# A change to a kernel

A Trainium2 kernel in Tile. Each change is traced through the code before it is run; then its result is given, and at the end why.

## The inputs

From the reference program:

~~~python
D_MODEL = 1024
BATCH = 1
SEQ = 256
DEPTH = 2
N_A = DEPTH // 2
N_B = DEPTH - N_A
CONV_WIDTH = 31
N_HEADS = 8
HEAD_DIM = 64
V_DIM = 2 * HEAD_DIM
QK_WIDTH = 2 * N_HEADS * HEAD_DIM
V_WIDTH = N_HEADS * V_DIM
N_BUCKETS = 32
MAX_DISTANCE = 128
Q_BLOCK = 128
N_EXPERTS = 16
N_GROUPS = 4
EXPERTS_PER_GROUP = N_EXPERTS // N_GROUPS
TOP_K = 2
D_EXPERT = 512
ALPHA = (2.0 * DEPTH) ** 0.25
BETA = (8.0 * DEPTH) ** -0.25
LN_EPS = 1e-5
DEPTH_2 = 1
N_META = 16
SSD_HEAD_DIM = 64
SSD_INNER = D_MODEL
SSD_HEADS = SSD_INNER // SSD_HEAD_DIM
SSD_GROUPS = 2
SSD_STATE = 128
SSD_CONV = 4
CHUNK = 128
SB_HEAD_DIM = 64
SB_WIDTH = D_MODEL
SB_HEADS = SB_WIDTH // SB_HEAD_DIM
MIX_WIDTH = SSD_INNER + SB_WIDTH
D_FF = 256 * ((8 * D_MODEL // 3 + 255) // 256)
FFN_CONV = 3
EPS = 1e-6
XBC_WIDTH = SSD_INNER + 2 * SSD_GROUPS * SSD_STATE
OFF_Z = 0
OFF_XBC = OFF_Z + SSD_INNER
OFF_DT = OFF_XBC + XBC_WIDTH
OFF_Q = OFF_DT + SSD_HEADS
OFF_K = OFF_Q + SB_WIDTH
OFF_V = OFF_K + SB_WIDTH
def setup_inputs(seed=0):
    out = dict(first_inputs(seed))
    for name, value in second_inputs(seed + 1).items():
        if name != "x":
            out[name + "_2"] = value
    return out
def setup_inputs(seed=0):
    import zlib
    import numpy as np
    out = dict(_drawn_inputs(seed))
    spreads = {}
    factors = {'b_subln_g': 2.852, 'ssd_conv_b_2': 6.832, 'ffn_conv_b_2': 8.0}
    for name, (base, spread) in spreads.items():
        noise = np.random.default_rng([zlib.crc32(name.encode()), seed]).standard_normal(out[name].shape)
        drawn = base * np.exp(spread * noise) if base else spread * noise
        out[name] = __import__('jax').numpy.asarray(drawn.astype(out[name].dtype))
    for name, factor in factors.items():
        out[name] = (out[name] * factor).astype(out[name].dtype)
    return out
~~~

## The kernel

This version passes the check below. Parts that the changes do not touch are left out, as marked.

~~~python
import math
from contextlib import ExitStack
import ml_dtypes
import numpy as np
import concourse.bass as bass
import concourse.tile as tile
from concourse import mybir
F32 = mybir.dt.float32
FR = mybir.dt.float32r
BF16 = mybir.dt.bfloat16
I32 = mybir.dt.int32
AF = mybir.ActivationFunctionType
ALU = mybir.AluOpType
AX = mybir.AxisListType
P = 128
D = 1024
KT = D // P
T = 256
TB = T // P
DEPTH = 2
CW = 31
NH = 8
N_BUCKETS = 32
MAX_DISTANCE = 128
NE = 16
NG = 4
EG = 4
DE = 512
CAP = 64
ALPHA = (2.0 * DEPTH) ** 0.25
LN_EPS = 1e-5
LAMBDA_INIT = 0.8 - 0.6 * math.exp(-0.3 * 1)
NMETA = 16
L = NMETA + T
SH = 16
EPS = 1e-6
DFF = 2816
FT = DFF // P
XT = 12
NEG = -1e30
RING2 = 16
RING3 = (4, 8)
RING4 = 8
W = dict(start=20, a=16, l0=16, lg=9, pos=(5, 8), f0=22, f1=22, l1=18, mix=20)
CONV_PE = (5, 6, 7)
TAPS = 4
# ... lines 47 to 53 stand in the diff
COLS = {
    "a": [("b_pw1", 16), ("w_dw", KT * CW), ("b_dw", KT), ("a_g", KT), ("a_b", KT)],
    "m": [("subln_g", 1), ("mix_g0", KT), ("mix_b0", KT), ("ffn_g0", KT), ("ffn_b0", KT), ("mix_g1", KT), ("mix_b1", KT),
          ("router_w", KT * NE)],
    "e": [("fin_g", KT), ("fin_b", KT), ("mix_pre", KT), ("cw", XT * 4), ("cb", XT), ("ssd_g", KT), ("sb_g", KT), ("mix_post", KT),
          ("ffn_pre", KT), ("fw", FT * 3), ("fb", FT), ("ssd_d", KT), ("w_dt", KT * 16)],
}
COL_AT = {}
for _g, _c in COLS.items():
    _n = 0
    for _name, _w in _c:
        COL_AT[_name] = (_g, _n)
        _n += _w
ROWS = [("b_pw2", D), ("mix_g0", D), ("mix_b0", D), ("ffn_g0", D), ("ffn_b0", D), ("mix_g1", D), ("mix_b1", D),
        ("ffn_post", D), ("router_b", NE), ("dt_bias", 16), ("a_log", 16), ("lam", 256)]
ROW_AT = {}
_n = 0
for _name, _w in ROWS:
    ROW_AT[_name] = (_n, _w)
    _n += _w
NROW = _n
def shape_constants():
    i = np.arange(P)
    tie = np.where(np.arange(4)[None, :] < np.arange(4)[:, None], 0.0, np.finfo(np.float32).tiny)
    last = np.ones((P, 3))
    last[:112, 2] = 0.0
    return {
        "m": {"ident": np.eye(P), "iota": np.broadcast_to(1 + np.arange(CAP), (P, CAP)), "tie": np.broadcast_to(tie.reshape(1, 16), (P, 16))},
        "mb": {"before": i[:, None] < i[None, :], "ones_b": np.ones((P, P))},
        "e": {"tri": i[:, None] <= i[None, :], "mean": np.full((P, P), 1.0 / D), "ntri": -(i[:, None] >= i[None, :]).astype(np.float32),
              "ones": np.ones((P, P)), "nones": -np.ones((P, P)), "last": last},
        "eb": {"ident_b": np.eye(P), "mgt": np.where(i[:, None] > i[None, :], NEG, 0.0), "mge": np.where(i[:, None] >= i[None, :], NEG, 0.0),
               "mge_last": np.where((i[:, None] >= i[None, 112:]) | (i[:, None] < 112), NEG, 0.0)},
    }
def bucket_onehot():
    m = np.arange(384)
    rel = 255 - m
    n = np.maximum(rel, 0)
    nf = np.maximum(n, 1).astype(np.float32)
    me = N_BUCKETS // 2
    large = me + (np.log(nf / np.float32(me)) / np.float32(math.log(MAX_DISTANCE / me)) * np.float32(N_BUCKETS - me)).astype(np.int32)
    large = np.minimum(large, N_BUCKETS - 1)
    b = np.where(n < me, n, large)
    oh = (b[None, :] == np.arange(N_BUCKETS)[:, None]) & (rel >= 0)[None, :]
    neg = np.where(rel >= 0, 0.0, NEG)[None, :]
    out = np.zeros((N_BUCKETS + 1, 384), np.float32)
    out[:N_BUCKETS] = oh
    out[N_BUCKETS:] = neg
    return out
CST, CST_AT = {}, {}
for _g, _c in shape_constants().items():
    _n = 0
    for _name, _v in _c.items():
        CST_AT[_name] = (_g, _n, _v.shape[1])
        _n += _v.shape[1]
    CST[_g] = np.concatenate([np.asarray(_v, np.float32) for _v in _c.values()], 1).astype(ml_dtypes.bfloat16 if _g.endswith("b") else np.float32)
def feat(v):
    v = np.asarray(v)
    return v.reshape(-1, P).T
def pack(I):
    g = {k: np.asarray(v) for k, v in I.items()}
    a = {}
    x = g["x"][0]
    a["x"] = x
    a["xT"] = x.T.reshape(KT, P, T).transpose(1, 0, 2)
    c = {}
    c["b_pw1"] = feat(g["a_b_pw1"][0])
    c["w_dw"] = g["a_w_dw"][0].T.reshape(KT, P, CW).transpose(1, 0, 2).reshape(P, -1)
    c["b_dw"] = feat(g["a_b_dw"][0])
    c["a_g"] = feat(g["a_ln_g"][0])
    c["a_b"] = feat(g["a_ln_b"][0])
# ... lines 125 to 142 left out
    c["router_w"] = g["router_w"].reshape(KT, P, NE).transpose(1, 0, 2).reshape(P, -1)
    w_in = g["w_in_2"][0]
    c["w_dt"] = w_in[:, 2560:2576].reshape(KT, P, 16).transpose(1, 0, 2).reshape(P, -1)
    for k, v in COLS.items():
        a[f"cols_{k}"] = np.concatenate([c[n] for n, _ in v], 1)
# ... lines 148 to 151 left out
    a["rows"] = np.concatenate([r[n] for n, _ in ROWS])[None]
# ... lines 153 to 171 left out
    for l in range(DEPTH):
        us = []
        for p in range(NE // 2):
# ... lines 175 to 195 left out
class Net:
    LAG = LAGS[0]
    def __init__(self, tc, I, out, dbg=None):
        self.tc = tc
        self.nc = tc.nc
        self.I = I
# ... lines 202 to 205 left out
        self.live = []
# ... lines 207 to 211 left out
        self.held = {}
# ... lines 213 to 218 left out
        self.held[name] = pool.tile(list(src.shape), BF16 if name[-1] == "b" else F32, name=name)
        dma(self.held[name], src)
    def col(self, name, j=0, n=1):
        g, at = COL_AT[name]
        return self.held[f"cols_{g}"][:, at + j:at + j + n]
    def cst(self, name):
        g, at, n = CST_AT[name]
        return self.held[f"cst_{g}"][:, at:at + n]
    def row(self, name, pool, tag, late=False):
        at, n = ROW_AT[name]
# ... lines 229 to 235 left out
        return self.ps.tile([P, 512], F32, tag="ps", name=name)
    def pool(self, ctx, name, bufs, side="right", **k):
        return ctx.enter_context(self.tc.tile_pool(name=name, bufs=bufs, side=side, reuse_waits="tile", **k))
# ... lines 239 to 260 left out
    def issue(self, ring):
# ... lines 262 to 264 left out
        t = self.rings[ring].tile([P, 1024], F32, tag="unit", name=f"u_{nm}_{i}_{s}")
# ... lines 266 to 270 left out
    def open_ring(self, ctx, ring, n):
        self.flush()
# ... lines 273 to 276 left out
    def flush(self, lag=0):
        while len(self.used) > lag:
            r = self.used.pop(0)
            if r in self.rings and self.issued < len(self.plan) and self.retire.get(r, self.plan[self.issued][0]) == self.plan[self.issued][0]:
                self.issue(r)
    def half(self, nm, i, s):
        if not self.live:
            self.flush()
# ... lines 285 to 287 left out
        self.flush(self.LAG)
# ... lines 289 to 291 left out
    def after(self, ins, prev):
        self.tc.add_manual_dep(ins.ins, prev.ins.name, mybir.DependencyInfo(mybir.DependencyClass.NoSync, mybir.DependencyReason.DATA), reason="order")
        return ins
    def preload(self, table):
        a = self.nc.scalar
        i = a.preload_act_table_set(table) if isinstance(table, str) else a.preload_act_table(table)
        self.tc.keep_in_program_order(i)
    def warm(self, n):
        pw = self.bank("warm")
        for _ in range(n):
            m = self.nc.tensor.matmul(pw, self.warm_b, self.warm_b[:, 0:1].to_broadcast([P, 512]), start=True, stop=True)
# ... lines 303 to 317 left out
        mm(ps, lh, rh, start=first, stop=False)
        mm(ps, lh, rl, start=False, stop=False)
        mm(ps, ll, rh, start=False, stop=last)
    def rsqrt(self, v, shape, name):
# ... lines 322 to 324 left out
        yi = y.bitcast(I32)
        nc.vector.tensor_scalar(yi, v.bitcast(I32), 1, None, op0=ALU.arith_shift_right)
        nc.vector.tensor_scalar(yi, yi, -1, 0x5F3759DF, op0=ALU.mult, op1=ALU.add)
        for _ in range(3):
# ... lines 329 to 332 left out
    def rsqrt_wide(self, pm, y, n, name):
# ... lines 334 to 336 left out
        if name == "mix":
            nc.scalar.activation(y, pm, AF.Ln, bias=self.eps)
        nc.vector.tensor_scalar(v, pm, EPS, None, op0=ALU.add)
        if name != "mix":
# ... lines 341 to 355 left out
    def normalize(self, src, dst, name, table=None):
# ... lines 357 to 366 left out
        if table:
            self.preload(table)
# ... lines 369 to 388 left out
    def build(self, phases="ABCDE"):
        tc, nc = self.tc, self.nc
        self.order(phases)
        with ExitStack() as ctx:
# ... lines 393 to 399 left out
            self.preload(AF.Sigmoid)
            self.warm(W["start"])
# ... lines 402 to 422 left out
            self.flush()
            c3.close()
            self.warm(W["f0"])
            self.normalize(src, xs, "f0")
# ... lines 427 to 434 left out
            self.flush()
# ... lines 436 to 440 left out
            if "E" in phases:
                self.warm(W["f1"])
                self.normalize(src, xs, "f1")
# ... lines 444 to 446 left out
    def inject(self, name):
        xs = [self.act.tile([P, D], F32, tag=f"xacc{tb}", name=f"inj_{name}{tb}") for tb in range(TB)]
# ... lines 449 to 466 left out
    def rel_bias(self, pool):
# ... lines 468 to 477 left out
        nc.scalar.dma_start(self.vecd, vec.unsqueeze(1).to_broadcast([NH, P, 384]))
# ... lines 479 to 486 left out
    def phase_a(self, late, early, c3):
# ... lines 488 to 513 left out
        def diags():
            n = 0
            for i in range(NPE):
                for k in range(0, CW, TAPS):
                    t = e4.tile([P, 2, TAPS, P], FR, tag="dg", name=f"dg{i}_{k}")
                    at, m = i * CW + k, min(TAPS, CW - k)
                    for s, w in enumerate((wch.bitcast(F32), wcl)):
# ... lines 521 to 525 left out
                        else:
                            nc.gpsimd.tensor_tensor(t[:, s, :m], self.ident.unsqueeze(1).to_broadcast([P, m, P]),
                                                    w[:, at:at + m].unsqueeze(2).to_broadcast([P, m, P]), ALU.mult)
# ... lines 529 to 540 left out
        res = [self.act.tile([P, D], F32, tag=f"xacc{tb}", name=f"res{tb}") for tb in range(TB)]
# ... lines 542 to 574 left out
        self.preload("natural_log_exp_and_others")
# ... lines 576 to 582 left out
        self.warm(W["a"])
        self.normalize(halves, n, "a", AF.Silu)
# ... lines 585 to 587 left out
        sh = a.tile([P, KT, T], FR, tag="ah", name="sh")
        sl = a.tile([P, KT, T], FR, tag="al", name="sl")
        def evac(j, pt):
            s = a2.tile([P, T], F32, tag="sil", name=f"sil{j}")
            nc.scalar.activation(s, pt, AF.Silu, bias=self.col("a_b", j), scale=self.col("a_g", j))
            nc.vector.tensor_copy(sh[:, j], s)
            nc.vector.tensor_tensor(sl[:, j], s, sh[:, j].bitcast(F32), ALU.subtract)
        self.to_fm(n, evac, "s")
        for tb in range(TB):
            self.tc.keep_in_program_order(nc.vector.scalar_tensor_tensor(res[tb], res[tb], ALPHA, bp2, op0=ALU.mult, op1=ALU.add))
        self.preload("natural_log_exp_and_others")
        self.proj_q("pw2", range(4), sh, sl, lo=nc.gpsimd, done= lambda tb, nh, pp: nc.vector.tensor_tensor(
            res[tb][:, nh * 512:(nh + 1) * 512], pp, res[tb][:, nh * 512:(nh + 1) * 512], ALU.add))
        self.rows[0] = self.mix_rows(0)
        self.warm(W["l0"])
        self.norm_rows(res, "l0", AF.Sigmoid)
        late.close()
        self.open_ring(c3, "ring4", RING4)
        return res
    def proj_q(self, nm, units, ah, al, done, pp=None, lo=None):
        pp = pp or [[self.bank(f"{nm}_{tb}{nh}") for nh in range(2)] for tb in range(TB)]
        k0 = 0
        for u in units:
            w = self.unit(nm, u)
            hl = {}
            steps = [(kk, tb, nh) for kk in range(2) for tb in range(TB) for nh in range(2)]
            if u == KT // 2 - 1:
                steps.sort(key=lambda x: x[1:])
            for kk, tb, nh in steps:
                if kk not in hl:
                    hl[kk] = self.split_half(w, kk, lo=lo if not k0 else None)
                    k0 += 1
                wh, wl = hl[kk]
                k = 2 * u + kk
                s = slice(nh * 512, nh * 512 + 512)
                t = slice(tb * P, tb * P + P)
                self.mm3(pp[tb][nh], ah[:, k, t], al[:, k, t], wh[:, s], wl[:, s], k == 0, k == KT - 1)
                if k == KT - 1:
                    done(tb, nh, pp[tb][nh])
        return pp
    def mix_rows(self, l, late=True):
        return [self.row(f"mix_{c}{l}", self.yy, t, late) for c, t in (("g", "yh"), ("b", "yl"))]
    def moe(self, l, n, gname, bname, last_rings, rows):
        nc = self.nc
        with ExitStack() as ctx:
            b1 = self.pool(ctx, f"mb1_{l}", 1)
            b2 = self.pool(ctx, f"mb2_{l}", 2)
            self.LAG = LAGS[1]
            self.retire = {r: f"moe{l}" for r in last_rings}
            xacc = n
            x1 = [self.act.tile([P, D], F32, tag=f"x{tb}", name=f"x1_{l}{tb}") for tb in range(TB)]
            g_row, b_row = rows
            half = b1.tile([P, KT // 2, T], F32, tag="xe", name=f"x1T{l}")
            x1T = [half[:, 0:2], half[:, 2:4]] + [b1.tile([P, 2, T], F32, tag=t, name=f"x1T{l}{t}") for t in ("S", "sT")]
            def evac(j, pt):
                d = x1T[j // 2][:, j % 2]
                if j // 2 % 2 == 0:
                    nc.vector.tensor_scalar(d, pt, self.col(gname, j), self.col(bname, j), op0=ALU.mult, op1=ALU.add)
                else:
                    nc.scalar.activation(d, pt, AF.Identity, bias=self.col(bname, j), scale=self.col(gname, j))
            self.to_fm(n, evac, f"x1T{l}")
            lg = self.bank(f"lg{l}")
            affT = b1.tile([NE, T], F32, tag="h", name=f"affT{l}")
            rw = self.col("router_w", 0, KT * NE).rearrange("p (k e) -> p k e", k=KT)
            for k in range(KT):
                nc.tensor.matmul(lg[:NE, :T], rw[:, k], x1T[k // 2][:, k % 2], start=k == 0, stop=k == KT - 1)
            nc.scalar.activation(affT, lg[:NE, :T], AF.Sigmoid)
            pa = self.bank(f"aff{l}")
            for tb in range(TB):
                nc.tensor.transpose(pa[:, tb * NE:(tb + 1) * NE], affT[:, tb * P:(tb + 1) * P], self.ident[:NE, :NE])
            aff = pa[:, :TB * NE].rearrange("p (t e) -> p t e", t=TB)
            self.warm(W["lg"])
            for tb, eng in enumerate((nc.vector, nc.gpsimd)):
# ... lines 661 to 668 stand in the diff
                st = sts[:, p % 2]
                for tb in range(TB):
                    nc.vector.tensor_tensor(st[:, tb], self.cst("iota").unsqueeze(1).to_broadcast([P, 2, CAP]),
                                            posm[:, tb, 2 * p:2 * p + 2].unsqueeze(2).to_broadcast([P, 2, CAP]), ALU.is_equal)
                return st
            def gather(p, st):
                xe = b1.tile([P, KT, P], F32, tag="xe", name=f"xe{l}{p}")
                for h in range(2):
                    px = self.bank(f"px{l}{p}{h}").rearrange("p (k s) -> p k s", k=4)
                    for k in range(4):
                        c = slice((4 * h + k) * P, (4 * h + k + 1) * P)
                        for tb in range(TB):
                            nc.tensor.matmul(px[:, k], x1[tb][:, c], st[:, tb].rearrange("p e s -> p (e s)"), start=tb == 0, stop=tb == TB - 1)
                    if h:
                        nc.scalar.activation(xe[:, 4 * h:4 * h + 4], px, AF.Copy)
                    else:
                        nc.vector.tensor_copy(xe[:, 4 * h:4 * h + 4], px)
                return xe
            def slots(p, st):
                pt = self.bank(f"pst{l}{p}")
                sT = sTs[:, p % 2]
                gc = b2.tile([P, 1], F32, tag="gc", name=f"gc{l}{p}")
                for tb in range(TB):
                    nc.tensor.transpose(pt[:, tb * P:(tb + 1) * P], st[:, tb].rearrange("p e s -> p (e s)"), self.ident)
                for e in range(2):
                    for tb in range(TB):
                        nc.tensor.matmul(pt[64 * e:64 * e + 64, TB * P:TB * P + 1], st[:, tb, e], gates[:, tb, 2 * p + e:2 * p + e + 1], start=tb == 0, stop=tb == TB - 1)
                nc.vector.tensor_copy(sT, pt[:, :TB * P].rearrange("p (t s) -> p t s", t=TB))
                nc.vector.tensor_copy(gc, pt[:, TB * P:TB * P + 1])
                return sT, gc
            def col2(ps, a, b, ra, rb, first, last):
                nc.tensor.matmul(ps[0:64], a, ra, start=first, stop=last)
                self.upped = nc.tensor.matmul(ps[64:128], b, rb, start=first, stop=last)
            def two_halves(i, s, k):
                return [self.half(f"moe{l}", i + e, s).rearrange("p (k n) -> p k n", k=k) for e in range(2)]
            def up(p, q, xe, name):
                ps = self.bank(f"{name}{l}{p}")
                for h in range(2):
                    for s in range(2):
                        wa, wb = two_halves(12 * p + 4 * q + 2 * h, s, 2)
                        for kk in range(2):
                            k = 4 * h + 2 * s + kk
                            col2(ps, xe[:, k, 0:64], xe[:, k, 64:128], wa[:, kk], wb[:, kk], k == 0, k == KT - 1)
                return ps
            def combine(yh, yl, sT, p, last=None, tbs=range(TB)):
                pin = (lambda ins: self.after(ins, self.upped)) if last and p < 7 else lambda ins: None
                for tb in tbs:
                    for nh in range(2):
                        pc = last[tb][nh] if last else self.bank(f"pc{l}{p}{tb}{nh}")
                        s = slice(nh * 512, nh * 512 + 512)
                        pin(nc.tensor.matmul(pc, sT[:, tb], yh[:, s], start=not last, stop=False))
                        pin(nc.tensor.matmul(pc, sT[:, tb], yl[:, s], start=False, stop=not last or p == 7))
# ... lines 721 to 728 stand in the diff
            def split(tb, high, low, eng):
                xh, xl = [self.act.tile([P, D], FR, tag=t, name=f"x{c}_{l}{tb}") for c, t in (("h", high), ("l", low))]
                nc.scalar.activation(xh, xacc[tb], AF.Copy)
                eng.tensor_tensor(xl, xacc[tb], xh.bitcast(F32), ALU.subtract)
                return xh, xl
            def residual(tb, xh, xl):
                for nh in range(2):
                    s = slice(nh * 512, (nh + 1) * 512)
                    nc.tensor.matmul(sums[tb][nh], identr, xh[:, s], start=True, stop=False)
                    nc.tensor.matmul(sums[tb][nh], identr, xl[:, s], start=False, stop=False)
            for p in range(8):
                if p == 7:
                    parts = split(0, "x0", "x1", nc.gpsimd)
                pg = up(p, 0, xe, "pg")
                if p == 7:
                    sums = [[self.bank(f"sum{l}{tb}{nh}") for nh in range(2)] for tb in range(TB)]
                    residual(0, *parts)
                    parts = split(1, "xacc0", "x0", nc.vector)
                pu = up(p, 1, xe, "pu")
                if p == 7:
                    residual(1, *parts)
                h = b1.tile([P, DE], F32, tag="h", name=f"h{l}{p}")
                nc.scalar.activation(h, pg, AF.Silu)
                if p == 7:
                    self.preload("natural_log_exp_and_others")
                nc.vector.tensor_tensor(h, h, pu, ALU.mult)
# ... lines 755 to 766 stand in the diff
                    combine(*prev, sums, [0])
                pt = self.bank(f"pht{l}{p}").rearrange("p (k s) -> p k s", k=4)
                for k in range(4):
                    nc.tensor.transpose(pt[:, k], h[:, k * P:(k + 1) * P], self.ident)
                hT = b1.tile([P, 4, P], F32, tag="h", name=f"hT{l}{p}")
                nc.scalar.activation(hT[:, 0:2], pt[:, 0:2], AF.Copy)
                nc.vector.tensor_copy(hT[:, 2:4], pt[:, 2:4])
                if prev:
                    combine(*prev, sums, [1] if sums else range(TB))
                py = [self.bank(f"py{l}{p}{nh}") for nh in range(2)]
                for hh in range(2):
                    for kk in range(2):
                        wa, wb = two_halves(12 * p + 8 + 2 * hh, kk, 1)
                        k = 2 * hh + kk
                        for nh in range(2):
                            s = slice(nh * 512, nh * 512 + 512)
                            col2(py[nh], hT[:, k, 0:64], hT[:, k, 64:128], wa[:, 0, s], wb[:, 0, s], k == 0, k == 3)
                yh = self.yy.tile([P, D], FR, tag="yh", name=f"yh{l}{p}")
                yl = self.yy.tile([P, D], FR, tag="yl", name=f"yl{l}{p}")
                for nh in range(2):
                    s = slice(nh * 512, nh * 512 + 512)
                    nc.scalar.activation(yh[:, s], py[nh], AF.Copy, scale=gc)
                    nc.vector.scalar_tensor_tensor(yl[:, s], py[nh], gc, yh[:, s].bitcast(F32), op0=ALU.mult, op1=ALU.subtract)
                prev = (yh, yl, sT, p)
            combine(*prev, sums)
            if f"y{2 * l + 1}0" in self.dbg:
                for tb in range(TB):
                    t = self.act.tile([P, D], F32, tag=f"xacc{tb}", name=f"d_{l}{tb}")
                    for nh in range(2):
                        nc.vector.tensor_copy(t[:, nh * 512:(nh + 1) * 512], sums[tb][nh])
                    self.dump(f"y{2 * l + 1}{tb}", t)
        self.LAG = LAGS[0]
        return [self.act.tile([P, D], F32, tag=f"xacc{tb}", name=f"y_{l}{tb}") for tb in range(TB)], sums
    def rank(self, pool, v, n, name):
        nc = self.nc
        g = v.shape[1]
        vi = v.unsqueeze(2).to_broadcast([P, g, n, n])
        vj = v.unsqueeze(3).to_broadcast([P, g, n, n])
        tie = self.cst("tie").rearrange("p (j i) -> p j i", j=4)[:, :n, :n].unsqueeze(1).to_broadcast([P, g, n, n])
        d = pool.tile([P, g, n, n], F32, tag="h", name=f"rkd_{name}")
        nc.vector.tensor_tensor(d, vi, vj, ALU.subtract)
        nc.vector.tensor_tensor(d, d, tie, ALU.is_ge)
        rk = pool.tile([P, g, n], F32, tag=f"rk{g}", name=f"rk_{name}")
        nc.vector.tensor_reduce(rk, d, AX.X, ALU.add)
        return rk
    def route(self, l, b1, aff):
        nc = self.nc
        t1 = lambda name, shape, dt=F32, tag=None: b1.tile(shape, dt, tag=tag or name, name=f"{name}{l}")
        sel = t1("sel", [P, TB * NG, EG])
        nc.vector.tensor_tensor(sel.rearrange("p (t g) e -> p t (g e)", t=TB), aff, self.rbias.unsqueeze(1).to_broadcast([P, TB, NE]), ALU.add)
        rk = self.rank(b1, sel, EG, f"e{l}")
        top = t1("top", [P, TB * NG, EG])
        nc.vector.scalar_tensor_tensor(sel, rk, 1.5, sel, op0=ALU.is_lt, op1=ALU.mult)
        gs = t1("gs", [P, TB, NG])
        nc.vector.tensor_reduce(gs.rearrange("p t g -> p (t g)"), sel, AX.X, ALU.add)
        nc.vector.tensor_scalar(top, rk, 1.5, None, op0=ALU.is_lt)
        rg = self.rank(b1, gs, NG, f"g{l}")
        mask = t1("mask", [P, TB, NE], tag="sel")
        maskb = t1("maskb", [P, TB, NE], BF16)
        for m in (maskb, mask):
            nc.vector.scalar_tensor_tensor(m.rearrange("p t (g e) -> p (t g) e", g=NG), rg.rearrange("p t g -> p (t g)").unsqueeze(2).to_broadcast([P, TB * NG, EG]),
                                           0.5, top, op0=ALU.is_lt, op1=ALU.mult)
        pp = self.bank(f"pos{l}")
        nc.tensor.matmul(pp[:, 0:16], self.cst("before"), maskb[:, 0], start=True, stop=True)
        nc.tensor.matmul(pp[:, 16:32], self.cst("ones_b"), maskb[:, 0], start=True, stop=False)
# ... lines 832 to 837 stand in the diff
        def weights():
            gsum = t1("gsum", [P, TB])
            gates = t1("gates", [P, TB, NE])
            nc.vector.tensor_tensor(gates, aff, mask, ALU.mult)
            nc.vector.tensor_reduce(gsum, gates, AX.X, ALU.add)
            nc.vector.reciprocal(gsum, gsum)
# ... lines 844 to 856 stand in the diff
            w = self.yy.tile([P, D], F32, tag="yl", name="ovw")[:, :512]
            nc.sync.dma_start(w, units[bass.ds(p * 12 + i, 1), :, kk * 512:(kk + 1) * 512].rearrange("o p n -> p (o n)"))
# ... lines 859 to 864 stand in the diff
                    pt = self.bank("ovt").rearrange("p (k s) -> p k s", k=4)
                    for k in range(4):
                        nc.tensor.transpose(pt[:, k], x1[tb][:, (4 * h + k) * P:(4 * h + k + 1) * P], self.ident)
                    nc.vector.tensor_copy(xT[:, 4 * h:4 * h + 4], pt)
                with tc.For_i(0, NE // 2) as p:
                    for s in range(2):
                        pq = []
                        for q in range(2):
                            ps = self.bank(f"ov{q}")
                            for k in range(KT):
                                nc.tensor.matmul(ps, xT[:, k], chunk(p, 4 * q + 2 * (k // 4) + s, k % 4), start=k == 0, stop=k == KT - 1)
                            pq.append(ps)
                        hh = self.yy.tile([P, 2, DE], F32, tag="yh", name="ovh")
                        h, hT = hh[:, 0], hh[:, 1].rearrange("p (k s) -> p k s", k=4)
                        nc.scalar.activation(h, pq[0], AF.Silu)
                        nc.vector.tensor_tensor(h, h, pq[1], ALU.mult)
                        pt = self.bank("ovt").rearrange("p (k s) -> p k s", k=4)
                        for k in range(4):
                            nc.tensor.transpose(pt[:, k], h[:, k * P:(k + 1) * P], self.ident)
                        nc.vector.tensor_copy(hT, pt)
                        for nh in range(2):
                            ps = self.bank("ovy")
                            for k in range(4):
                                nc.tensor.matmul(ps, hT[:, k], chunk(p, 8 + 2 * (k // 2) + s, 2 * (k % 2) + nh), start=k == 0, stop=k == 3)
                            x = xacc[tb][:, nh * 512:(nh + 1) * 512]
                            nc.vector.scalar_tensor_tensor(x, ps, gov[:, tb, s:s + 1], x, op0=ALU.mult, op1=ALU.add)
                    sh = b1.tile([P, NE - 2], F32, tag="sel", name="ovsh")
                    nc.vector.tensor_copy(sh, gov[:, tb, 2:])
                    nc.vector.tensor_copy(gov[:, tb, :NE - 2], sh)
    def attention(self, n, c3):
        nc = self.nc
        late, early = ExitStack(), ExitStack()
        a = self.pool(late, "pcl", 1)
        self.wsp = self.pool(late, "wspc", 3)
        e1 = self.pool(early, "pce", 1)
        if self.vecd is None:
            self.rel_bias(e1)
        e2 = self.pool(early, "pce2", 2)
        e4 = self.pool(early, "pce4", 4)
        g_row = self.row("ffn_g0", self.yy, "yh")
        b_row = self.row("ffn_b0", self.yy, "yl")
        top = ExitStack()
        ex = self.pool(top, "pcx", 1)
        xh = ex.tile([P, KT, T], FR, name="cxh")
        xl = ex.tile([P, KT, T], FR, name="cxl")
        def evac(j, pt):
            t = e4.tile([P, 384], F32, tag="e", name=f"xt{j}")[:, :T]
            self.moved = nc.scalar.activation(t, pt, AF.Identity, bias=self.col("ffn_b0", j), scale=self.col("ffn_g0", j))
            nc.vector.tensor_copy(xh[:, j], t)
            (nc.gpsimd if j in (1, 3, 5) else nc.vector).tensor_tensor(xl[:, j], t, xh[:, j].bitcast(F32), ALU.subtract)
        w0 = self.unit("wk", 0)
        ahead = [self.split_half(w0, 0, nc.gpsimd, self.rooted), self.split_half(w0, 1, nc.vector, self.scaled)]
        self.to_fm(n, evac, "x2T")
        first = [(nc.vector, self.moved)]
        lp = self.row("lam", e1, "lam").rearrange("p (a b d) -> p a b d", a=2, b=2)
        lpp = e1.tile([P, 2, 64], F32, name="lpp")
        le = self.tiny.tile([P, 2], F32, tag="le", name="le")
        nlam = e1.tile([P, 1], F32, name="nlam")
        gl = e1.tile([P, 1], F32, name="gl")
        xacc = n
        def dense(nm, u, done):
            w = None if ahead else self.unit(nm, u)
            if nm == "wk":
                pb = self.bank(f"{nm}{u}").rearrange("p (s t) -> p s t", s=2)
            for s in range(2):
                if nm == "wq":
                    pb = {s: self.bank(f"{nm}{u}{s}")[:, :T]}
                wh, wl = [t.rearrange("p (k m) -> p k m", k=KT) for t in (ahead.pop(0) if ahead else self.split_half(w, s, *first.pop() if first else ()))]
                for k in range(KT):
                    self.mm3(pb[:, s] if nm == "wk" else pb[s], wh[:, k], wl[:, k], xh[:, k], xl[:, k], k == 0, k == KT - 1)
                if nm == "wq":
                    done(s, pb[s])
            if nm == "wk":
                done(slice(0, 2), pb)
        V = [e1.tile([P, D], F32, name=f"V{tb}") for tb in range(TB)]
        def values(nh):
            pp = [self.bank(f"wv{nh}{tb}") for tb in range(TB)]
            for u in range(2):
                w = self.unit("wv", 2 * nh + u)
                for s in range(2):
                    wh, wl = [t.rearrange("p (k m) -> p k m", k=2) for t in self.split_half(w, s)]
                    for kk in range(2):
                        k = 4 * u + 2 * s + kk
                        for tb in range(TB):
                            t = slice(tb * P, tb * P + P)
                            self.mm3(pp[tb], xh[:, k, t], xl[:, k, t], wh[:, kk], wl[:, kk], k == 0, k == KT - 1)
            for tb in range(TB):
                nc.scalar.activation(V[tb][:, nh * 512:(nh + 1) * 512], pp[tb], AF.Copy)
        def project(u):
            kq = []
            for nm in ("wk", "wq"):
                t = e2.tile([P, 2, T], F32, tag=nm, name=f"{nm}T{u}")
                dense(nm, u, lambda s, pb: nc.scalar.activation(t[:, s], pb, AF.Copy))
                kq.append(t)
            return kq
        def bias(u):
            bt = e2.tile([P, 2, 256], F32, tag="bt", name=f"bt{u}")
            nc.scalar.dma_start(bt, bass.AP(tensor=self.vecd.tensor, offset=self.vecd.offset + 2 * u * P * 384 + P - 1, ap=[[383, P], [P * 384, 2], [1, 256]]))
            return bt
        def scores(u, kt, qt):
            bt = bias(u)
# ... lines 966 to 980 left out
            for b in range(2):
                for hh in range(2):
# ... lines 983 to 987 left out
                    nc.vector.tensor_reduce(m[:, 0:1], e[:, :256], AX.X, ALU.max, negate=True)
                    nc.vector.tensor_reduce(m[:, 1:2], e[:, 256:], AX.X, ALU.max, negate=True)
# ... lines 990 to 1012 left out
        def attend(u, pTs):
# ... lines 1014 to 1027 left out
            nc.vector.tensor_tensor(o.rearrange("p q h d -> p (q h) d"), po.rearrange("p q h d -> p (q h) d"),
                                    r.unsqueeze(2).to_broadcast([P, 4, P]), ALU.mult)
# ... lines 1030 to 1040 left out
        nc.vector.tensor_reduce(le, lpp, AX.X, ALU.add)
# ... lines 1042 to 1047 left out
        for tb in range(TB):
            self.tc.keep_in_program_order(nc.vector.scalar_tensor_tensor(xacc[tb], n[tb], ALPHA, g_row, op0=ALU.mult, op1=ALU.mult))
            nc.vector.scalar_tensor_tensor(xacc[tb], b_row, ALPHA, xacc[tb], op0=ALU.mult, op1=ALU.add)
# ... lines 1051 to 1058 left out
        t1 = flipped(1, p1)
        p2 = scores(2, *kq)
        o1 = attend(1, t1)
# ... lines 1062 to 1064 left out
        top.close()
# ... lines 1066 to 1069 left out
        add = lambda tb, nh, pp: nc.vector.tensor_tensor(
            xacc[tb][:, nh * 512:(nh + 1) * 512], pp, xacc[tb][:, nh * 512:(nh + 1) * 512], ALU.add)
        pp = self.proj_q("wo", range(0, 1), oh, ol, add)
        finish(2, o2)
        t3 = flipped(3, p3)
        self.proj_q("wo", range(1, 2), oh, ol, add, pp)
        o3 = attend(3, t3)
        self.proj_q("wo", range(2, 3), oh, ol, add, pp)
# ... lines 1078 to 1080 left out
        self.proj_q("wo", range(3, 4), oh, ol, add, pp)
        self.rows[1] = self.mix_rows(1, False)
        self.warm(W["l1"])
        self.norm_rows(xacc, "l1", AF.Sigmoid)
        late.close()
        self.open_ring(c3, "ring4", RING4)
        return xacc
    def second(self, n):
        tc, nc = self.tc, self.nc
        self.flush()
# ... lines 1091 to 1110 left out
    def mixer(self, ctx, n, hT, xih, xil, e1):
# ... lines 1112 to 1151 left out
        def dense(done, at=0, n=L, nm="win", rhs=None):
# ... lines 1153 to 1167 left out
        def conv(t, dst):
            def done(pb):
# ... lines 1170 to 1176 left out
                st["silu"] = nc.scalar.activation(dst, dst, AF.Silu)
# ... lines 1178 to 1209 left out
        def ssd_dt():
# ... lines 1211 to 1222 left out
            v.tensor_tensor(x, pd[:, :3 * SH].rearrange("p (c h) -> p c h", c=3), st["rt"].unsqueeze(2).to_broadcast([P, 3, SH]), ALU.mult)
            v.tensor_tensor(x, x, db.unsqueeze(1).to_broadcast([P, 3, SH]), ALU.add)
# ... lines 1225 to 1236 left out
            v.tensor_tensor(dt, dt, self.cst("last").unsqueeze(2).to_broadcast([P, 3, SH]), ALU.mult)
            self.tc.keep_in_program_order(nc.scalar.activation(al, al, AF.Exp))
            v.scalar_tensor_tensor(Adt, dt, -1.0, al.unsqueeze(1).to_broadcast([P, 3, SH]), op0=ALU.mult, op1=ALU.mult)
            self.dump("dt", dt)
        def ssd_decay():
            pa = self.bank("pacs")
            W = 3 * SH
            mm(pa[:, 0:W], tri, Adt.rearrange("p c h -> p (c h)"), start=True, stop=True)
            mm(pa[:, W:W + 2 * SH], ones, Adt[:, 0:2].rearrange("p c h -> p (c h)"), start=True, stop=True)
            v3 = lambda a, b: pa[:, a:b].rearrange("p (c h) -> p c h", h=SH)
            nc.vector.tensor_scalar(nA, v3(0, W), -1.0, None, op0=ALU.mult)
            nc.vector.tensor_tensor(dec, v3(W, W + 2 * SH), nA[:, 0:2], ALU.add)
            nc.vector.tensor_copy(cdec, pa[:, W + SH:W + 2 * SH])
# ... lines 1250 to 1277 left out
        def xtrans(j):
# ... lines 1279 to 1283 left out
            nc.vector.tensor_tensor(Xdt[:, :, s].rearrange("p c (h d) -> p c h d", h=2), px[:, :3 * P].rearrange("p (c h d) -> p c h d", c=3, h=2),
                                    dt[:, :, hs].unsqueeze(3).to_broadcast([P, 3, 2, 64]), ALU.mult)
        def xdecay(j):
            s = slice(j * P, (j + 1) * P)
            hs = slice(2 * j, 2 * j + 2)
            for c in range(2):
                nc.gpsimd.tensor_tensor(Xdd[c][:, s].rearrange("p (h d) -> p h d", h=2), Xdt[:, c, s].rearrange("p (h d) -> p h d", h=2),
                                        dec[:, c, hs].unsqueeze(2).to_broadcast([P, 2, 64]), ALU.mult)
        prev = [self.act.tile([P, D], F32, tag=f"xacc{c}", name=f"prev{c}") for c in range(2)]
        def states(g):
# ... lines 1294 to 1297 left out
            nc.scalar.activation(prev[0][:, s], ps[0], AF.Copy)
            v3 = lambda t: t.rearrange("p (h d) -> p h d", h=8)
            nc.vector.tensor_tensor(v3(prev[1][:, s]), v3(ps[0]), cdec[:, 8 * g:8 * g + 8].unsqueeze(2).to_broadcast([P, 8, 64]), ALU.mult)
            nc.vector.tensor_tensor(prev[1][:, s], ps[1], prev[1][:, s], ALU.add)
        tiles = [(8, BC[:, 0]), (9, BC[:, 1]), (10, BC[:, 2]), (11, BC[:, 3])] + [(t, xs[:, t]) for t in range(KT)]
# ... lines 1303 to 1345 left out
        def ssd_head(h):
# ... lines 1347 to 1352 left out
            if i == 0:
                yd[j] = self.bank(f"yd{j}")
                for c, (q, w) in enumerate(QC[1:]):
                    mm(yd[j][:, q + YO:q + YO + w], prev[c][:, j * P:(j + 1) * P], BC[:, 2 + g, q + M0:q + M0 + w], start=True, stop=True)
# ... lines 1357 to 1378 left out
        def sb_scores(h):
# ... lines 1380 to 1383 left out
            add = dict(start=False, stop=True, skip_group_check=True)
# ... lines 1385 to 1399 left out
        def sb_sum(h, e):
            z = zs[h]
            add = dict(start=False, stop=True, skip_group_check=True)
# ... lines 1403 to 1406 left out
            mm(z[:, N1 - N2:N1 + N2].rearrange("p (r n) -> p r n", r=2)[:, :, N2 - N3:], nones, e[:, N1 + N2:].unsqueeze(1).to_broadcast([P, 2, N3]), **add)
# ... lines 1408 to 1423 left out
        def zdone(j):
            def done(pb):
# ... lines 1426 to 1428 left out
                st["silu"] = nc.scalar.activation(zf, zf, AF.Silu)
# ... lines 1430 to 1457 left out
        self.preload(AF.Silu)
# ... lines 1459 to 1491 left out
    def plan_next(self):
        if not self.live:
            self.flush()
        nm, i = self.live[0][:2]
        return nm, i
    def ffn(self, hT, mixT, e1):
        nc = self.nc
        with ExitStack() as ctx:
            f1 = self.pool(ctx, "f1", 1)
# ... lines 1501 to 1504 left out
            g_row = self.row("ffn_post", f1, "g_row")
            rm = f1.tile([P, NM], F32, name="rm")
            rf = f1.tile([P, NM], F32, name="rf")
            self.warm(W["mix"])
            self.rsqrt_wide(self.pmm, rm, NM, "mix")
# ... lines 1510 to 1515 left out
            sums = [f1.tile([P, NM], F32, name=f"sqa_f{i}") for i in range(2)]
# ... lines 1517 to 1561 left out
            def rms_f():
# ... lines 1563 to 1567 left out
                self.preload(AF.Gelu_apprx_tanh)
# ... lines 1569 to 1580 left out
            def finish(tb):
                ss = self.tiny.tile([P, 2], F32, tag="fss", name=f"fss{tb}")
                o = f1.tile([P, D], F32, tag=f"o{tb}", name=f"o{tb}")
# ... lines 1584 to 1617 left out
    I = {}
    for name, v in arrays.items():
        I[name] = nc.dram_tensor(f"in_{name}", v.shape, mybir.dt.from_np(v.dtype), kind="ExternalInput").ap()
# ... lines 1621 to 1625 left out
~~~

## The check

Each version is built for the chip and then run in the instruction-level simulator with its race detector on. The run must end, and the outputs must be finite and agree with the reference within bounds. A version can fail by a data race, a semaphore race, a deadlock, NaN or inf, wrong values, a read of memory that it has not written, or a refusal by the build. The simulator fills memory that was never written with NaN and refuses most reads of bytes that still belong to an earlier tile. Tile gives a tile its slot at its first write; tiles of one tag take their slots in the order in which the code first writes them, while other ready work may be reordered; a deadlock over slots is found when the kernel is built. The race detector takes semaphore waits and drains, with what follows from them, as order. Queue order serves between TensorE's matmuls and transposes, except in the row-tile case below; on another engine it does not order a compute instruction's write after an earlier compute instruction's read, whatever the distance. It also counts as data races, when nothing orders them, two engines on one PSUM bank and 32-partition quadrant, reads included; two matmuls from different row tiles of one tiling mode into one bank and quadrant; and two Pool instructions in which different Q7 cores both read or both write the same 16 partitions, the cores being counted from each operand's start partition. A wait on an engine's compute instruction covers its earlier compute instructions. Most reads of SBUF or PSUM bytes last written under another tensor's name are refused, padding included.

## Change 1, to the kernel above

~~~diff
--- before.py
+++ after.py
@@ -47,7 +47,6 @@
 POOL_LO = (4, 11)
 DIAGS = 5
 LO_DVE = 4
-OVER = 2
 LAGS = (6, 2, 2)
 M0 = NMETA - 2
 NM = L - M0
@@ -661,8 +660,7 @@
                 self.affine(eng, x1[tb], n[tb], g_row, b_row)
             for tb in range(TB):
                 self.tc.keep_in_program_order(nc.scalar.activation(xacc[tb], x1[tb], AF.Copy, scale=ALPHA))
-            posm, weights = self.route(l, b1, aff)
-            self.preload(AF.Silu)
+            posm, nmax, weights = self.route(l, b1, aff)
             sts = b1.tile([P, 2, TB, 2, CAP], F32, tag="S", name=f"S{l}")
             sTs = b1.tile([P, 2, TB, P], FR, tag="sT", name=f"sT{l}")
             def select(p):
@@ -721,8 +719,10 @@
                         if not last:
                             nc.vector.tensor_tensor(xacc[tb][:, s], pc, xacc[tb][:, s], ALU.add)
             st = select(0)
+            self.overflow(l, b1, x1, weights, nmax, xacc)
+            self.preload(AF.Silu)
             xe = gather(0, st)
-            gates, gov, nmax = weights()
+            gates, _ = weights()
             prev = sums = None
             identr = b1.tile([P, P], FR, name=f"identr{l}")
             nc.vector.tensor_copy(identr, self.ident)
@@ -755,12 +755,6 @@
                 sT, gc = slots(p, st)
                 if p < 7:
                     st = select(p + 1)
-                if p == OVER:
-                    if prev:
-                        combine(*prev)
-                        prev = None
-                    self.flush()
-                    self.overflow(l, b1, x1, gov, nmax, xacc)
                 if p < 7:
                     xe = gather(p + 1, st)
                 if sums:
@@ -832,6 +826,10 @@
         nc.tensor.matmul(pp[:, 16:32], self.cst("before"), maskb[:, 1], start=False, stop=True)
         nc.tensor.matmul(pp[:, 32:48], self.cst("ones_b"), maskb[:, 0], start=True, stop=False)
         nc.tensor.matmul(pp[:, 32:48], self.cst("ones_b"), maskb[:, 1], start=False, stop=True)
+        nmf = t1("nmf", [P, 1])
+        nc.vector.tensor_reduce(nmf, pp[:, 32:48], AX.X, ALU.max)
+        nmax = t1("nmax", [P, 1], I32)
+        nc.vector.tensor_copy(nmax, nmf)
         posm = t1("posm", [P, TB, NE])
         nc.vector.scalar_tensor_tensor(posm, pp[:, 0:32].rearrange("p (t e) -> p t e", t=TB), 1.0, mask, op0=ALU.add, op1=ALU.mult)
         self.warm(W["pos"][l])
@@ -844,13 +842,9 @@
             nc.vector.tensor_tensor(gates, gates, gsum.unsqueeze(2).to_broadcast([P, TB, NE]), ALU.mult)
             gov = t1("gov", [P, TB, NE], tag="top")
             nc.vector.scalar_tensor_tensor(gov, posm, CAP + 0.5, gates, op0=ALU.is_gt, op1=ALU.mult)
-            nmf = t1("nmf", [P, 1])
-            nc.vector.tensor_reduce(nmf, pp[:, 32:48], AX.X, ALU.max)
-            nmax = t1("nmax", [P, 1], I32)
-            nc.vector.tensor_copy(nmax, nmf)
-            return gates, gov, nmax
-        return posm, weights
-    def overflow(self, l, b1, x1, gov, nmax, xacc):
+            return gates, gov
+        return posm, nmax, weights
+    def overflow(self, l, b1, x1, weights, nmax, xacc):
         nc, tc = self.nc, self.tc
         units = self.I[f"moe{l}"]
         def chunk(p, i, kk):
@@ -859,6 +853,7 @@
             return w
         count = nc.values_load(nmax[0:1, 0:1], min_val=0, max_val=T)
         with tc.If(count > CAP):
+            _, gov = weights()
             for tb in range(TB):
                 xT = b1.tile([P, KT, P], F32, tag="xe", name="ovx")
                 for h in range(2):
~~~

### Trace

1. The diff in order.
- Constants: `OVER = 2` goes. Its one printed use, `if p == OVER`, goes too.
- `moe`, head: `route` now returns `posm, nmax, weights`, and `self.preload(AF.Silu)` leaves this place.
- `moe`, after `combine` is defined: `select(0)`, then `self.overflow(l, b1, x1, weights, nmax, xacc)`, then the preload, `gather(0, st)`, and `gates, _ = weights()`.
- Expert loop: the block at p == 2 goes (combine of `prev`, `self.flush()`, `overflow`).
- `route`: `nmf` and `nmax` (b1, own tags) are computed straight after the `pp[:, 32:48]` matmuls.
- `weights`: loses `nmf`/`nmax` and returns `gates, gov`.
- `overflow`: takes `weights` and calls it first inside `tc.If(count > CAP)`. Tiles touched there are `gsum`, `gates`, `gov` (tag "top"), then the old `ovx` (tag "xe"), `ovw`/`ovh` (tags "yl"/"yh"), `ovsh` (tag "sel") and PSUM banks of tag "ps".

2. Is `nmax` sound where it now stands? The columns `pp[:, 32:48]` are written by two matmuls with `ones_b`, the first with start=True and the second with stop=True. The reduce runs on VectorE, which may read PSUM. It gives [P,1] F32, and `tensor_copy` casts that to I32 under the name `nmax`. `values_load(nmax[0:1, 0:1])` comes later in program order, so it has a writer and a tracked dependency. The value is the largest token count per expert, at most 256 = T. This closes.

3. Does removing the loop block lose an order or a result? At p == 2 `prev` was set to None after an early combine. Without the block, `if prev: combine(*prev, sums, [1] if sums else range(TB))` does the same addition at p == 2. `combine` adds pc into `xacc` and `overflow` adds into `xacc`; both are tracked accesses to the same tiles. Addition order changes only rounding. The initial `xacc = ALPHA * x1` is written by ScalarE before `overflow`, so the base value exists. The removed `self.flush()` only issued ring loads earlier, and `half` and `unit` flush themselves. The If body uses `self.yy` tiles and not the rings. No fault follows here.

4. What do the moved `overflow` tiles displace? `ovx` takes tag "xe" in b1 (bufs 1). The earlier tile of that tag is `half` (x1T), last read by the `lg` matmuls and before those written in `to_fm`; those are all earlier. The next one is `xe` of `gather(0)`, first written after the If. So the order half, ovx (tb 0), ovx (tb 1), xe0 is served. Tags "yl" and "yh" held `b_row` and `g_row`, whose printed readers (the `affine` calls) are earlier. Both close.

5. `weights()` is now traced twice, once in the If and once after `gather(0)`. Per call, `gsum` and `gates` have their own tags and `gov` has tag "top", all with one slot. First call: `gov` needs `top` released, and the last readers of `top` are the two `scalar_tensor_tensor` lines that write `maskb` and `mask`. That is earlier, so it closes. Second call: `gates` #2 needs `gates` #1 released, and #1 is last read inside the If by the `gov` line. `gov` #2 needs `gov` #1 released, which is last used by `nc.vector.tensor_copy(gov[:, tb, :NE - 2], sh)` and the loop around it. Both of these put call 2 after the If. In isolation that is a forward order and is sound.

6. What does call 2 read? It reads `aff` (bank `pa`), `mask` and `posm`, through `nc.vector.tensor_tensor(gates, aff, mask, ALU.mult)` and the `gov` line. So the lifetime of each of the three now extends past the whole If. `posm` has its own tag in b1, with no other printed user of it, so it holds its slot harmlessly. `mask` and `pa` need a look.

7. `mask = t1("mask", [P, TB, NE], tag="sel")`. Does anything in the If want tag "sel"? Yes: `sh = b1.tile([P, NE - 2], F32, tag="sel", name="ovsh")`, first written by `nc.vector.tensor_copy(sh, gov[:, tb, 2:])` at the end of the For_i body. `b1` is `self.pool(ctx, f"mb1_{l}", 1)`, so tag "sel" has exactly one slot. By hand for l = 0:
- `sel` takes slot 0. It is released after the `gs` reduce.
- `mask` takes slot 0. Its accessors are its write, the `posm` line, the gates multiply of call 1 (in the If), and the gates multiply of call 2 (after the If).
- `ovsh` (tb = 0) needs slot 0. It must wait for the release of `mask`, which depends on every accessor of it, call 2 included.

8. Could call 2's multiply be scheduled ahead of the If? That multiply is itself the first write of `gates` #2. Tag "gates" has one slot, and tiles of one tag are first written in code order, so #2 follows #1. `gates` #1 is first written inside the If. The If is scheduled as one unit, with nothing outside interleaved. The multiply therefore needs the whole If finished, the If contains the first write of `ovsh`, and that write needs the multiply. The cycle is: `ovsh` write → `mask` release → call 2 multiply → `gates` #1 release → end of If → `ovsh` write.

9. Does the cycle depend on the data, for instance on count never exceeding 64? No. Slots are assigned while the kernel is built, and the body of the If is traced whatever `count` turns out to be. Previously `gates, gov, nmax = weights()` ran once and before the block, so `mask` had its last reader before `ovsh` and the slot was free. The same cycle exists in both layers, and l = 0 meets it first.

10. `pa` also stays live over the If, while the body takes banks `ovt`, `ov0`, `ov1`, `ovt`, `ovy`, `ovy`. The bank count of `self.ps` is in the omitted lines, so it cannot be settled whether that alone would block. It is not needed for the finding. PSUM access order on the body's own banks `ovt`, `ov0`, `ov1` and `ovy` is unchanged.

11. The preload of Silu now follows `overflow`. The Silu activation inside the If has no preload of its own just before it. The Trainium skill's "ScalarE: Activation LUTs" says a compiler back-end pass puts a table load before every activation that needs one, so this is no nearer fault than the cycle.

12. Weighing. The `nmax` move, the tag "xe"/"yl"/"yh" traffic and the removed combine all close. The extended life of `mask` against `ovsh`, in the single "sel" slot, is a closed wait on every schedule and is met while slots are assigned, before any instruction runs. The forecast is a slot deadlock found at build.

Verdict before the run: it deadlocks (chance of passing: 4 in 100).

### Result

The version deadlocked.

~~~text
DeadlockException: Deadlock detected!
Tile ov0_1863 (needed by I-1851, BassTileLoopBlock from kernel.py::864) is waiting for a slot of tag 'ps' of pool 'ps' (bufs=8); only 1 of that tag's slots is held (by aff0_1753), but this control-flow block can't start until as many are free as its body uses.
If the tiles on a line above must be live at the same time, raise bufs= for their tag or give some of them another tag.
  line 1617, in kernel: with tile.TileContext(nc) as tc:
~~~

## Trying a fix

The message names tag `ps`, not `sel`. All 8 slots have to be free for the `For_i` body: it draws ten banks (`ov0`, `ov1`, `ovt` and two `ovy` for each `s`). One slot is held by `aff0`, the bank `pa`. Its last reader is the gates multiply of the second `weights()`, which waits for the first call's `gates`, inside the If. Calling `weights()` inside the If and again after it set this off. The `mask` against `ovsh` cycle of steps 7 and 8 stands behind it on tag `sel`. A repair can end the bank's life before the If and keep `mask` out of `ovsh`'s way. An SBUF copy of `aff` in the spent `rk8` slot, and `ovsh` under the idle tag `h`, do both and keep `gov` computed on demand.

~~~diff
--- before.py
+++ after.py
@@ -815,4 +815,6 @@
         nc.vector.tensor_reduce(gs.rearrange("p t g -> p (t g)"), sel, AX.X, ALU.add)
         nc.vector.tensor_scalar(top, rk, 1.5, None, op0=ALU.is_lt)
+        affs = t1("affs", [P, TB, NE], tag="rk8")
+        nc.vector.tensor_copy(affs, aff)
         rg = self.rank(b1, gs, NG, f"g{l}")
         mask = t1("mask", [P, TB, NE], tag="sel")
@@ -837,5 +839,5 @@
             gsum = t1("gsum", [P, TB])
             gates = t1("gates", [P, TB, NE])
-            nc.vector.tensor_tensor(gates, aff, mask, ALU.mult)
+            nc.vector.tensor_tensor(gates, affs, mask, ALU.mult)
             nc.vector.tensor_reduce(gsum, gates, AX.X, ALU.add)
             nc.vector.reciprocal(gsum, gsum)
@@ -884,5 +886,5 @@
                             x = xacc[tb][:, nh * 512:(nh + 1) * 512]
                             nc.vector.scalar_tensor_tensor(x, ps, gov[:, tb, s:s + 1], x, op0=ALU.mult, op1=ALU.add)
-                    sh = b1.tile([P, NE - 2], F32, tag="sel", name="ovsh")
+                    sh = b1.tile([P, NE - 2], F32, tag="h", name="ovsh")
                     nc.vector.tensor_copy(sh, gov[:, tb, 2:])
                     nc.vector.tensor_copy(gov[:, tb, :NE - 2], sh)
~~~

`aff0` is now last read by the copy, ahead of the If, so all 8 banks can be free. `affs` takes 128 bytes, as `rk` does, after `top` has read it. `ovsh` follows the `rank` difference tiles and precedes the loop's `h`, so neither tag grows. `mask`, `posm` and `affs` live across the If in slots that its body never wants. What remains is the Silu table inside the branch and fresh tiles of one tag on both sides of the If. Chance of passing: 81 in 100.

The patched version passed the check.

The pass confirms that the patched version builds and computes right on the inputs of the check, though it was not run on a chip. The patch cures the fault and keeps the change whole, with `gov` still computed inside the If; it gives up one small VectorE copy and an SBUF slot held longer. The two remedies were not tested apart, so neither the `sel` cycle nor the need for the move of `ovsh` is proven. The words "computed on demand" above go too far: `gates, _ = weights()` runs the `gov` line again after the If, whatever the count, and nothing reads that result. Another repair is open in the code and was not tried: computing `gates` once ahead of the If and leaving only the `gov` line inside would also end the reads of `aff` and `mask` before the block.

## Why change 1 failed

The rule that decides the case comes from the message: this control-flow block, the `For_i`, can't start until as many slots of tag `ps` are free as its body uses. The loop body names ten banks, more than the 8 slots, so it waits for all 8. A bank with a later reader that cannot run ahead of the block stays held, and the wait never ends. Here that reader is the second multiply, which needs the one slot of `gates`. In the kernel before the change, `weights()` ran once and ahead of the block, so no reader of `aff` or `mask` came later.

On a chip. The build stops while the instructions are being ordered, so no program exists and nothing reaches a chip.

The trace in hindsight. Steps 5, 6 and 8 hold: the second multiply has to follow the If and keeps `mask` and `pa` live over it. The cycle that the build reported is the one over the banks.
Step 10 saw that bank and left it open for want of the bank count. A [P, 512] F32 tile fills one 2 KiB bank and PSUM has 8, so tag `ps` can have 8 slots at most. Its list "`ovt`, `ov0`, `ov1`, `ovt`, `ovy`, `ovy`" covers the `ovt` before the loop and one `s`; the loop body itself has 10 tiles.
Step 12 puts the deadlock in the "sel" slot, where the message names `ps`. The `mask` and `ovsh` cycle follows from the code but was not shown by a run; the patched version ends it as well, by giving `ovsh` the tag `h`.

To carry over. When a change leaves a tile with a reader that must come after a control-flow block, as a helper called both inside and after the block can do, count its slot as held while the block waits to start, PSUM banks included. Where the body itself first writes all the tiles of that tag that it uses, compare the slots left free with what the body uses of that tag, which is never more than the tag's slots: a body that names ten such tiles of an 8-slot tag needs all 8 free.
